# A change to a kernel

A Trainium2 kernel in raw Bass. Each change is traced through the code before it is run; then its result is given, and at the end why.

## The inputs

From the reference program:

~~~python
D_MODEL = 1024
BATCH = 1
SEQ = 256
DEPTH = 2
HEAD_DIM = 64
POOL_WIDTH = D_MODEL // 4
POOL_WINDOWS = (2, 4, 8, 16)
N_POOL_GROUPS = len(POOL_WINDOWS)
POOL_GC = POOL_WIDTH // N_POOL_GROUPS
ATTN_WIDTH = D_MODEL - POOL_WIDTH
N_ATTN_HEADS = ATTN_WIDTH // HEAD_DIM
DIL_PATTERNS = ((128, 1), (512, 4), (2048, 16))
HEADS_PER_PATTERN = N_ATTN_HEADS // len(DIL_PATTERNS)
ROT_DIM = HEAD_DIM // 4
ROPE_THETA = 500000.0
BLK = 128
D_FF = 4 * D_MODEL
PLE_DIM = 256
EPS = 1e-6
DEPTH_2 = 1
GRID_W = 64
CTX_LEN = 256
DN_HEADS = 4
DN_DK = 128
DN_DV = 128
DN_KEY = DN_HEADS * DN_DK
DN_VAL = DN_HEADS * DN_DV
DN_CONV = 3
CHUNK = 64
SC_WIDTH = 512
SC_CONV = 3
FN_GROUPS = 4
FN_GROUP_DIM = 128
FN_WIDTH = FN_GROUPS * FN_GROUP_DIM
N_BRANCH = 3
D_FF_2 = ((8 * D_MODEL // 3 + 255) // 256) * 256
IN_SIZES = (2 * DN_KEY + DN_VAL, DN_VAL, 4 * DN_HEADS, 3 * SC_WIDTH, FN_WIDTH)
N_IN = 2 * DN_KEY + DN_VAL + DN_VAL + 4 * DN_HEADS + 3 * SC_WIDTH + FN_WIDTH
def setup_inputs(seed=0):
    out = dict(first_inputs(seed))
    for name, value in second_inputs(seed + 1).items():
        if name != "x":
            out[name + "_2"] = value
    return out
def setup_inputs(seed=0):
    import zlib
    import numpy as np
    out = dict(_drawn_inputs(seed))
    spreads = {}
    factors = {'norm1': 4.89,
     'pool_scale': 5.317,
     'norm3': 200.0,
     'ctx_2': 34.408,
     'c_ctx_2': 52.512,
     'norm1_g_2': 6.743,
     'dn_onorm_g_2': 178.795,
     'b_gate_2': 8.0,
     'norm2_g_2': 64.0,
     'final_g_2': 28.112,
     'norm2': 7.203,
     'dn_a_log_2': 3.393,
     'dn_dt_bias_2': 3.375,
     'w_fn_out_2': 3.956}
    for name, (base, spread) in spreads.items():
        noise = np.random.default_rng([zlib.crc32(name.encode()), seed]).standard_normal(out[name].shape)
        drawn = base * np.exp(spread * noise) if base else spread * noise
        out[name] = jnp.asarray(drawn.astype(out[name].dtype))
    for name, factor in factors.items():
        out[name] = (out[name] * factor).astype(out[name].dtype)
    return out
~~~

## The kernel

This version passes the check below. Parts that the changes do not touch are left out, as marked.

~~~python
from contextlib import ExitStack
import numpy as np
import concourse.bass as bass
from concourse import mybir
F32 = mybir.dt.float32
F32R = mybir.dt.float32r
I32 = mybir.dt.int32
ALU = mybir.AluOpType
ACT = mybir.ActivationFunctionType
AX = mybir.AxisListType
P = 128
T = 256
# ... lines 13 to 15 left out
DEPTH = 2
HEAD = 64
GROUPS = ((128, 1), (512, 4), (2048, 16))
HPG = 4
POOL_WINDOWS = (2, 4, 8, 16)
ROT = HEAD // 4
THETA = 500000.0
FF = 4096
FF2 = 2816
DN_H = 4
GRID_W = 64
EPS = 1e-6
BIG = 1e30
LEVELS = 7
QSCALE = HEAD ** -0.5
TWO_PI = 2.0 * np.pi
MAGIC = 1.5 * 2.0 ** 23
PI_A = 6.28125
PI_B = 0.0019350051879882812
PI_C = float(TWO_PI - PI_A - PI_B)
RAW = 4
PIECES = 4
CH = 2048
PW = CH // 2
MOD_PAIRS = 6 * D // 512
MOD_CHUNKS = 2 * MOD_PAIRS
# ... lines 42 to 51 stand in the diff
        ("dft_cos", 2 * T), ("dft_nsin", 2 * T), ("dft_ch", 2 * P),
    ):
        out[name] = (at, width)
        at += width
    return out, at
def const_tables():
    cols, total = const_columns()
    a = np.zeros((P, total), np.float64)
    def put(name, v):
        s, w = cols[name]
        a[:, s:s + w] = v
    p = np.arange(P)[:, None]
# ... lines 64 to 81 stand in the diff
    put("mod_sum", p % 32 == np.arange(2)[None, :])
    put("ln_q", np.log(P ** -0.5))
    mask = np.zeros((P, 3, 384))
    for g, (window, dil) in enumerate(GROUPS):
        for qt in range(TT):
            k = np.arange(P * (qt + 1))[None, :]
            dist = p + P * qt - k
            ok = (dist >= 0) & (dist % dil == 0) & (dist // dil <= window // dil)
            mask[:, g, P * qt:P * qt + k.size] = np.where(ok, 0.0, -BIG)
    put("mask", mask.reshape(P, -1))
    t = np.arange(T)
    cnt = np.zeros((P, 2, T))
    for i in range(2):
        for h in range(2):
            cnt[HEAD * h:HEAD * (h + 1), i] = 1.0 / np.minimum(t + 1, POOL_WINDOWS[2 * i + h])
    put("inv_cnt", cnt.reshape(P, -1))
    put("cum0", p <= f)
    put("cum1", p >= f)
    put("up0", np.where(f >= p, BIG, -BIG))
    put("up1", np.where(f <= p, BIG, -BIG))
    put("lo0", np.where(f < p, -BIG, BIG))
    put("lo1", np.where(f > p, -BIG, BIG))
    sib = np.zeros((P, LEVELS, P))
    for l in range(LEVELS):
        sib[:, l] = (p >> (l + 1) == f >> (l + 1)) & (p >> l != f >> l)
    put("sib", sib.reshape(P, -1))
    tt = np.arange(TT)[None, :, None] * P + np.arange(P)[:, None, None]
    ang = TWO_PI * ((tt * t[None, None, :]) % T) / T
    put("dft_cos", (np.cos(ang) / np.sqrt(T)).reshape(P, -1))
    put("dft_nsin", (-np.sin(ang) / np.sqrt(T)).reshape(P, -1))
    ang = TWO_PI * ((p * f) % P) / P
    put("dft_ch", np.concatenate([np.cos(ang), np.sin(ang)], 1) / np.sqrt(P))
    return a.astype(np.float32)
# ... lines 115 to 119 left out
def vec_columns():
    out, at = {}, DEPTH * LV
# ... lines 122 to 138 left out
class Banks:
    def __init__(self, full, free):
        self.full, self.free = full, free
# ... lines 142 to 152 left out
    def filled(self, mm, bank):
        self.n_full[bank] += 1
        mm.then_inc(self.full[bank], 1)
    def bank(self, name):
        return self.uses[name]
    def wait_full(self, eng, name, nth=0):
        eng.wait_ge(self.full[self.uses[name]], self.fulls[name] + nth)
# ... lines 160 to 201 left out
    for at, entry in ((0, ("mod", 2 * j)), (2, ("mod", 2 * j + 1)), (3, ("modr", j)), (4, ("modc", j))):
        FFN_EXTRA[0].setdefault(16 + 4 * (j - 6) + at, []).append(entry)
ATT = [attention_order(layer) for layer in range(DEPTH)]
# ... lines 205 to 211 left out
class Stream:
    def __init__(self):
        self.chunks, self.at, self.split, self.direct = [], {}, {}, {}
    def add(self, name, src, n=CH, direct=False):
        self.at[name] = len(self.chunks)
# ... lines 217 to 223 left out
    def piece(self, name, half):
        return (2 * self.split[name] + half) % PIECES
    def pieces(self, name, half=0):
        return 2 * self.split[name] + half + 1
# ... lines 228 to 231 left out
def two_blocks(nc, a, out):
    K, NK = const_columns()
    V, ROWS_A, NV = vec_columns()
    with ExitStack() as ctx:
# ... lines 236 to 238 left out
        def S(name):
            if name not in sems:
                sems[name] = ctx.enter_context(nc.semaphore(name))
            return sems[name]
# ... lines 243 to 271 left out
        ps = [ctx.enter_context(nc.psum_tensor(f"bank{b}", [P, 512], F32)) for b in range(8)]
# ... lines 273 to 275 left out
        class Arena:
            def __init__(self, at=0):
                self.at = at
            def __call__(self, *shape):
                n = int(np.prod(shape))
# ... lines 281 to 285 left out
                elif len(shape) == 3:
                    v = v.rearrange("p (a b c) -> p a b c", a=shape[0], b=shape[1])
                return v
        def col(name, i=0, n=1):
            s = K[name][0] + i
            return kt[:, s:s + n]
        def vcol(name, i=0):
            return vec[:, V[name] + i:V[name] + i + 1]
        ident, ones = col("ident", 0, P), col("ones", 0, P)
        eps_col, lnq_col = col("eps"), col("ln_q")
# ... lines 296 to 358 left out
        st = Stream()
# ... lines 360 to 374 left out
        for layer in range(DEPTH):
# ... lines 376 to 378 left out
        def chunk(layer, s):
            if s < LAYER_CHUNKS:
                return layer, s
            return (layer + 1, s - LAYER_CHUNKS) if layer + 1 < DEPTH else ("post", s - LAYER_CHUNKS)
        def split_hi(act, name, halves=(0, 1)):
            n = st.width(name)
            for half in halves:
                slot = st.piece(name, half)
                if half == 0:
                    act.wait_ge(landed[st.slot(name)], st.loads(name))
                v = st.pieces(name, half) - PIECES
                if v > 0:
                    act.wait_ge(pieces_done, v)
                nc.scalar.activation(whi[:, slot, 0:n], raw[:, st.slot(name), n * half:n * (half + 1)],
                                     ACT.Copy).then_inc(hi_ready, 1)
        def split_lo(dve, name, halves=(0, 1)):
            n = st.width(name)
            for half in halves:
                slot = st.piece(name, half)
                dve.wait_ge(hi_ready, st.pieces(name, half))
                nc.vector.tensor_tensor(wlo[:, slot, 0:n], raw[:, st.slot(name), n * half:n * (half + 1)],
# ... lines 400 to 408 left out
        def project(pe, name, out_tile, kts, act_hi, act_lo, wait_act=None, first=True, last=True):
# ... lines 410 to 412 left out
            for half in range(2):
                slot = st.piece(name, half)
                pe.wait_ge(lo_ready, st.pieces(name, half))
                for m in range(ms):
                    bank, c = out_tile(m)
                    o = ps[bank][:, c:c + T]
                    for k in range(kp):
                        f = half * kp + k
# ... lines 421 to 423 left out
                        mm = three(pe, o, whi[:, slot, at:at + P], wlo[:, slot, at:at + P],
                                   act_hi[f], act_lo[f],
                                   start=first and half == 0 and k == 0 and c == 0,
                                   stop=last and half == 1 and k == kp - 1)
                mm.then_inc(pieces_done, 1)
        def project_rows(pe, name, first_bank, hi, lo, first, last, half_way):
            for half in range(2):
                slot = st.piece(name, half)
                pe.wait_ge(lo_ready, st.pieces(name, half))
                for n in range(2):
                    w = slice(512 * n, 512 * (n + 1))
                    for t in range(TT):
                        tok = slice(P * t, P * (t + 1))
                        mm = three(pe, ps[first_bank + 2 * n + t][:, :], hi[half][:, tok], lo[half][:, tok],
                                   whi[:, slot, w], wlo[:, slot, w], start=first and half == 0,
                                   stop=last and half == 1)
                    if last and half == 1 and n == 0:
                        mm.then_inc(half_way, 1)
                mm.then_inc(pieces_done, 1)
        def turn_rows(pe, use, bank, rows, c):
            b = banks.claim(pe, use, bank)
            for i in range(2):
                for t in range(TT):
                    at = P * (2 * (c % 2) + i)
                    mm = nc.tensor.transpose(ps[b][:, T * i + P * t:T * i + P * (t + 1)],
                                             rows[2 * (c // 2) + t][:, at:at + P], ident)
# ... lines 450 to 458 left out
        def project_tokens(pe, name, bank):
            for half in range(2):
                slot = st.piece(name, half)
                pe.wait_ge(lo_ready, st.pieces(name, half))
                for t in range(TT):
                    o = ps[bank][:, T * t:T * (t + 1)]
                    for k in range(4):
                        f = 4 * half + k
                        mm = three(pe, o, in_hi[f][:, P * t:P * (t + 1)], in_lo[f][:, P * t:P * (t + 1)],
                                   whi[:, slot, 256 * k:256 * (k + 1)], wlo[:, slot, 256 * k:256 * (k + 1)],
                                   start=half == 0 and k == 0 and t == 0, stop=half == 1 and k == 3)
                mm.then_inc(pieces_done, 1)
        def wide(v, n):
            return v.unsqueeze(1).broadcast_to([P, n, T])
# ... lines 473 to 478 left out
        def pair(b):
            return ps[b][:, :].rearrange("p (m t) -> p m t", m=2)
# ... lines 481 to 559 left out
        def pe_delta(pe, part, d_, take, fill):
# ... lines 561 to 567 left out
            for i in range(4 if lat else 2):
                pe.wait_ge(*told("sq", i + 1))
                b = C(f"l2{i}")
                F(nc.tensor.matmul(ps[b][:, :], ones, scr[i % 2], start=True, stop=True), b)
            pe.wait_ge(*told("g", 1))
            b = C("cum")
            for g in range(4):
                d, n = chunk_of(g)
                gg = d_.ba_g[:, n, 4 * d:4 * d + 4]
                nc.tensor.matmul(ps[b][:, 4 * g:4 * g + 4], col(f"cum{d}", 0, P), gg, start=True, stop=True)
                mm = nc.tensor.matmul(ps[b][:, 16 + 4 * g:20 + 4 * g], ones, gg, start=True, stop=True)
            F(mm, b)
            fill("norm")
            for n in range(TT):
                pe.wait_ge(*told("kn", 2))
                b = C(f"kt{n}")
                for hh in range(DN_H):
                    mm = nc.tensor.transpose(ps[b][:, P * hh:P * (hh + 1)], k_n[:, hh, P * n:P * (n + 1)], ident)
                F(mm, b)
                b = C(f"vt{n}")
                for hh in range(DN_H):
                    mm = nc.tensor.transpose(ps[b][:, P * hh:P * (hh + 1)], v_n[:, hh, P * n:P * (n + 1)], ident)
                F(mm, b)
            fill("tok")
            for i, g in enumerate(BY_CHUNK):
# ... lines 593 to 595 left out
                F(nc.tensor.matmul(ps[b][:, :], ones, g_X[:, g, :], start=True, stop=True), b)
# ... lines 597 to 612 left out
            for n in range(TT):
                pe.wait_ge(*told("P", n + 1))
                b = C(f"x0{n}")
                for hh in range(DN_H):
                    mm = nc.tensor.transpose(ps[b][:, P * hh:P * (hh + 1)], h4(g_A[:, 2 + n, :])[:, hh, :], ident)
                F(mm, b)
            fill("x0")
            for lv in range(1, LEVELS):
# ... lines 621 to 640 left out
                for n in range(TT):
                    pe.wait_ge(*told("N", 2 * (lv - 1) + n + 1))
                    b = C(f"t{lv}{n}")
                    for hh in range(DN_H):
                        mm = nc.tensor.transpose(ps[b][:, P * hh:P * (hh + 1)], h4(g_A[:, 2 + n, :])[:, hh, :], ident)
# ... lines 646 to 663 left out
            for step in range(2):
                for d in range(2):
                    g = group_of(d, step)
                    if lat or step == 1:
                        if step == 1:
                            pe.wait_ge(*told("state", d + 1))
                        elif lat:
# ... lines 671 to 716 left out
        def act_delta(act, part, d_, fill):
# ... lines 718 to 770 left out
            for n in range(TT):
                nc.scalar.activation(d_.rest(g_X, n), per_pair(ident), ACT.Copy).then_inc(S("dn_XI"), 1)
# ... lines 773 to 801 left out
        def dve_delta(dve, part, d_, fill):
# ... lines 803 to 871 left out
            for i, g in enumerate(BY_CHUNK):
# ... lines 873 to 878 left out
                nc.vector.tensor_tensor(h4(scr[1 + i % 2]), h4(scr[0]), all_heads(col(f"lo{d}", 0, P)), ALU.max).then_inc(
                    S("dn_dl"), 1)
                if lat:
                    nc.vector.tensor_tensor(h4(g_dec[:, g, :]), h4(scr[0]), all_heads(col(f"up{d}", 0, P)),
# ... lines 883 to 894 left out
            for n in range(TT):
                b = W(f"x0{n}")
                dve.wait_ge(*told("XI", n + 1))
                free(nc.vector.tensor_tensor(d_.other(g_X, n), per_pair(ident), ps[b][:, :].rearrange("p (h n s) -> p h n s", h=DN_H, s=2),
# ... lines 899 to 910 left out
            for lv in range(1, LEVELS):
                for n in range(TT):
                    b = W(f"z{lv}{n}")
                    free(nc.vector.tensor_tensor(h4(z_sm[:, n, :]), h4(ps[b][:, :]), all_heads(col("sib", P * lv, P)),
# ... lines 915 to 960 left out
        def pool_delta(pool, part, d_):
# ... lines 962 to 966 left out
            for g in range(4):
                d, n = chunk_of(g)
                g_v.tensor_tensor(h4(g_X[:, g, :]), all_heads(col(f"cum{d}", 0, P)),
                                  per_head(d_.ba_g[:, n, 4 * d:4 * d + 4]), ALU.mult).then_inc(S("dn_tg"), 1)
            for n in range(TT):
                g_v.tensor_copy(d_.rest(g_T, n), per_pair(ident))
            for n in range(TT):
# ... lines 974 to 976 left out
                g_v.tensor_tensor(h4(g_A[:, 2 + n, :]), h4(g_A[:, n, :]), all_heads(col("sib", 0, P)), ALU.mult)
                pool.drain().then_inc(S("dn_P"), 1)
                g_v.tensor_tensor(d_.other(g_T, n), per_pair(ident),
# ... lines 980 to 1004 left out
        L = Arena()
# ... lines 1006 to 1008 left out
        z_raw = [L(2, T) for _ in range(2)]
        z_cos = [L(2, T) for _ in range(2)]
        z_sin = [L(2, T) for _ in range(2)]
        tab_c, tab_s = L(T), L(T)
# ... lines 1013 to 1069 left out
        def _(pe):
            full = banks.filled
            tr = lambda o, x: nc.tensor.transpose(o, x, ident)
            def mod_columns(j):
                b = banks.bank(f"mod{j}")
                pe.wait_ge(S("mod_copied"), j + 1)
                for i in range(4):
                    mm = nc.tensor.matmul(ps[b][:, 2 * i:2 * i + 2], mod_rows[j % 4][:, P * i:P * (i + 1)],
                                          col("mod_sum", 0, 2), start=True, stop=True)
                full(mm, b)
# ... lines 1080 to 1093 left out
            def ctx_beta_alpha(take):
# ... lines 1095 to 1100 left out
                full(mm, b)
            def features_first(pair_names, src, arrived):
                for c in range(4):
# ... lines 1104 to 1109 left out
                    full(mm, b)
            take = ring(range(8))
            pe.wait_ge(S("consts"), 16)
            pe.wait_ge(S("rows_landed"), 16 * 2)
            b = banks.claim(pe, "vec", take())
            nc.tensor.transpose(ps[b][:, 0:ROWS_A], rows_ab[0:ROWS_A, 0:P], ident[0:ROWS_A, 0:ROWS_A])
            nb_rows = NV - ROWS_A
            full(nc.tensor.transpose(ps[b][:, ROWS_A:NV], rows_ab[0:nb_rows, P:2 * P], ident[0:nb_rows, 0:nb_rows]), b)
            pe.wait_ge(S("pos_ready"), 1)
            b = banks.claim(pe, "rows", take())
            nc.tensor.matmul(ps[b][:, 0:T], ones[0:1, :], pos_f, start=True, stop=True)
            full(nc.tensor.matmul(ps[b][:, T:T + 16], ones[0:1, :], dn_row, start=True, stop=True), b)
            features_first(lambda c: banks.claim(pe, f"x{c}", take()), in_tok,
                           lambda c: pe.wait_ge(S(f"x_landed{c // 2}"), 16) if c % 2 == 0 else None)
            for layer in range(DEPTH):
                W = lambda use: banks.wait_full(pe, (layer, use))
                low, high = ring([0, 1, 2, 3]), ring([4, 5, 6, 7])
                CL = lambda use: banks.claim(pe, (layer, use), low())
                C = lambda use: banks.claim(pe, (layer, use), high())
                wait = lambda name, n, per: pe.wait_ge(S(name), layer * per + n)
                def ssq(use, n, b):
                    wait("ssq_in", n, 3)
                    if n != 2:
                        mm = nc.tensor.matmul(ps[b][:, 0:T], ones, red, start=True, stop=True)
                    if n != 3:
                        for t in range(TT):
# ... lines 1136 to 1146 stand in the diff
                        b = CL(f"s{hd}")
                        lo, m = HEAD * (hd % 2), hd // 2
                        qh, kh = q_r[lo:lo + HEAD, m, :], k_r[lo:lo + HEAD, m, :]
                        nc.tensor.matmul(ps[b][:, 0:P], qh[:, 0:P], kh[:, 0:P], start=True, stop=True)
                        full(nc.tensor.matmul(ps[b][:, P:P + T], qh[:, P:T], kh, start=True, stop=True), b)
                for s in range(6):
                    b = C(f"qk{s}")
                    project(pe, (layer, s), lambda m: (b, T * m), KT, in_hi, in_lo,
                            (lambda f: wait("n1_act", f + 1, KT)) if s == 0 else None)
                    if s == 0:
                        wait("side_landed", 16 * 3, 16 * 3)
                        b = CL("p")
                        for k in range(2):
# ... lines 1160 to 1175 stand in the diff
                scores(1)
                b = C("u")
                project(pe, (layer, 8), lambda m: (b, T * m), KT, in_hi, in_lo)
                scores(2)
                for kind, x in ATT[layer]:
                    if kind == "T":
                        i = T_ORDER.index(x)
                        wait("prob_ready", i + 1, 12)
                        b = CL(f"pT{x}")
                        e = prob[:, x, :]
                        tr(ps[b][:, 0:P], e[:, 0:P])
                        tr(ps[b][:, P:2 * P], e[:, P:2 * P])
                        full(tr(ps[b][:, 2 * P:3 * P], e[:, 2 * P:3 * P]), b)
                    elif kind == "V":
                        n = V_ORDER.index(x)
                        wait("probT_ready", 2 * n + 2, 12)
                        wait("v_ready", x // 2 + 1, 3)
                        b = CL(f"pv{x}")
                        for i in range(2):
                            hd = 2 * x + i
                            pt = probT[:, T_ORDER.index(hd) % 4, :]
                            vh = v_t[:, :, HEAD * hd:HEAD * (hd + 1)]
                            o = ps[b][HEAD * i:HEAD * (i + 1), :]
                            nc.tensor.matmul(o[:, 0:T], vh[:, 0, :], pt[:, 0:T], start=True, stop=False,
                                             skip_group_check=True)
                            mm = nc.tensor.matmul(o[:, P:T], vh[:, 1, :], pt[:, T:T + P], start=False, stop=True,
                                                  skip_group_check=True)
                        full(mm, b)
                    elif kind == "v2":
                        b = C("v2")
                        project_tokens(pe, (layer, 9), b)
                    elif kind == "pool":
                        wait("pool_y", 1, 1)
                        b = CL("pool")
# ... lines 1210 to 1212 left out
                        full(mm, b)
                    elif kind == "mod":
                        mod_chunk(x, high)
                    elif kind == "modc":
                        mod_columns(x)
                    elif kind == "ctx":
# ... lines 1219 to 1221 left out
                    elif kind == "ba":
                        ctx_beta_alpha(low)
                todo = list(range(10, 46))
                def step():
# ... lines 1226 to 1232 left out
                    elif kind == "up":
# ... lines 1234 to 1236 left out
                        if j == SSQ2_AT:
                            ssq("ssq2", 2, C("ssq2"))
# ... lines 1239 to 1245 left out
                    for kind, x in FFN_EXTRA[layer].get(s, []):
                        if kind == "mod":
                            mod_chunk(x, high)
                        elif kind == "modc":
# ... lines 1250 to 1263 left out
                for c in range(4):
                    if c == 2:
                        ssq("ssq3", 3, banks.claim(pe, (layer, "ssq3"), 3))
# ... lines 1267 to 1271 left out
            def sum_tiles(b, src, signal, before, per):
                for k in range(KT):
                    if k % per == 0:
                        pe.wait_ge(S(signal), before + k // per + 1)
                    mm = nc.tensor.matmul(ps[b][:, 0:T], ones, src[:, k, :], start=k == 0, stop=k == KT - 1)
                full(mm, b)
            b = C("norm1")
            for k in range(KT):
# ... lines 1280 to 1284 left out
                mm = nc.tensor.matmul(ps[b][:, 0:T], ones, pre_x[:, k, :], start=k == 0, stop=k == KT - 1)
            full(mm, b)
# ... lines 1287 to 1297 left out
            for g in range(4):
                pe.wait_ge(S("fn_u"), g // 2 + 1)
                for t in range(TT):
                    b = C(f"fch{g}{t}")
                    full(nc.tensor.matmul(ps[b][:, 0:T], fn_u[g // 2][:, g % 2, P * t:P * (t + 1)], col("dft_ch", 0, T),
                                          start=True, stop=True), b)
            for i in range(2):
                pe.wait_ge(S("o_sq"), i + 1)
                b = C(f"onorm{i}")
                full(nc.tensor.matmul(ps[b][:, :], ones, scr[i], start=True, stop=True), b)
            for c in range(2):
                pe.wait_ge(S("fn_ch"), 4 * (c + 1))
                b = C(f"fpos{c}")
                for i in range(2):
                    for t in range(TT):
                        o = ps[b][:, T * i:T * (i + 1)]
                        nc.tensor.matmul(o, fn_ch[:, t, 2 * c + i, 0:P], col("dft_cos", T * t, T),
                                         start=t == 0, stop=False, skip_group_check=True)
                        mm = nc.tensor.matmul(o, fn_ch[:, t, 2 * c + i, P:2 * P], col("dft_nsin", T * t, T),
                                              start=False, stop=t == TT - 1, skip_group_check=True)
                full(mm, b)
# ... lines 1319 to 1359 left out
            for half in range(2):
                for t in range(TT):
                    c = 2 * half + t
                    pe.wait_ge(S("y_cols"), 4 * (half + 1))
                    b = C(f"y_out{c}")
                    for k in range(4):
                        mm = tr(ps[b][:, P * k:P * (k + 1)], h[:, 4 * half + k, P * t:P * (t + 1)])
                    full(mm, b)
        @block.scalar
        def _(act):
            full = lambda use: banks.wait_full(act, use)
# ... lines 1371 to 1386 left out
            b = full("vec")
# ... lines 1388 to 1399 left out
            for c in range(4):
                b = full(f"x{c}")
                nc.scalar.activation(h[:, 2 * c:2 * c + 2, :], pair(b), ACT.Copy)
# ... lines 1403 to 1409 left out
            for layer in range(DEPTH):
                W = lambda use: full((layer, use))
# ... lines 1412 to 1414 left out
                def norm_hi(name, at, ready, tiles=range(KT), to=all_hi):
                    for k in tiles:
                        ready(k)
                        nc.scalar.activation(to[k], h[:, k, :], ACT.Identity,
# ... lines 1419 to 1427 left out
                            act.drain()
                    if s == 3:
                        nc.scalar.activation(tok_rstd, tok_rstd, ACT.Ln, scale=1.0 / D, bias=eps_col)
                        act.drain()
                        nc.scalar.activation(tok_rstd, tok_rstd, ACT.Exp, scale=-0.5)
                        act.drain()
                        for t in range(TT):
                            nc.scalar.activation(in_tok[:, t, :], in_tok[:, t, :], ACT.Copy, scale=tok_rstd[:, t:t + 1])
                        act.drain().then_inc(S("ctx_scaled"), 1)
                split_hi(act, chunk(layer, 1))
                if layer == CTX_LAYER:
                    act.dma_start(in_tok, a["ctx_2"][0].rearrange("(t p) d -> p t d", p=P)).then_inc(S("ctx_landed"), 16)
                square_tiles()
                b = W("p")
                nc.scalar.activation(phi[:, :, :], pair(b), ACT.Copy).then_inc(S("p_hi"), 1)
                for s in range(6):
                    if s:
                        split_hi(act, chunk(layer, s + 1))
                    done(s)
                    if s == 1:
                        if layer == 0:
                            act.wait_ge(S("w_ba_landed"), 16)
                            nc.scalar.activation(ba_hi[:, :, :], w_ba[:, :, :], ACT.Copy).then_inc(S("w_ba_hi"), 1)
                        b = W("ssq1")
                        free(nc.scalar.activation(rstd_w[:, :], ps[b][:, 0:T + 4], ACT.Ln, scale=1.0 / D, bias=eps_col), b)
                        act.drain()
# ... lines 1454 to 1460 stand in the diff
                    act.drain().then_inc(S("z_raw"), 1)
                if layer == CTX_LAYER:
                    for c in range(4):
                        b = W(f"ctx{c}")
                        if c == 0:
                            act.wait_ge(S("mod_early"), 1)
                            wait("ssq_in", 1, 3)
                        for m in range(2):
                            k = 2 * c + m
                            ins = nc.scalar.activation(hc[:, k, :], ps[b][:, T * m:T * (m + 1)], ACT.Identity,
                                                       scale=gains[:, 1, k:k + 1], bias=modc[:, k, 1:2])
                        free(ins, b)
                        act.drain().then_inc(S("hc_ready"), 1)
                def values(c):
                    done((6, 7, 9)[c])
                    b = bank(f"v{c}")
                    for t in range(TT):
                        ins = nc.scalar.activation(v_t[:, t, 256 * c:256 * (c + 1)], ps[b][:, T * t:T * (t + 1)],
                                                   ACT.Copy, scale=rstd_w[:, T + 2 * t:T + 2 * t + 1])
                    free(ins, b)
                    act.drain().then_inc(S("v_ready"), 1)
                def exps(first, last):
                    for n in range(first, last):
                        hd = HEADS[n]
                        wait("max_ready", n + 1, 12)
                        g, batch, i = hd // HPG, n // 6, hd % 2
# ... lines 1487 to 1504 left out
                for kind, x in ATT[layer]:
# ... lines 1506 to 1516 left out
                    elif kind == "V":
                        b = W(f"pv{x}")
                        nc.scalar.activation(xhi[:, 2 + x, :], ps[b][:, 0:T], ACT.Copy).then_inc(S("cat_hi"), 1)
                    elif kind == "v2":
                        values(2)
                    elif kind == "pool":
# ... lines 1523 to 1528 left out
                    elif kind == "modr":
                        mod_copy(x)
                    elif kind == "conv":
# ... lines 1532 to 1540 left out
                def step():
# ... lines 1542 to 1551 left out
                    if kind == "up":
                        done(s)
                        b = bank(f"up{j}")
                        free(nc.scalar.activation(relu[j % 2], pair(b), ACT.Relu), b)
# ... lines 1556 to 1590 left out
                def next_input(c):
                    if layer + 1 < DEPTH:
# ... lines 1593 to 1596 left out
                for c in range(4):
# ... lines 1598 to 1603 left out
                    elif c < 3:
# ... lines 1605 to 1609 left out
            W = full
# ... lines 1611 to 1613 left out
            act.wait_ge(S("h1_ready"), 4 * DEPTH)
            nc.scalar.activation(h_sq, h[:, :, :], ACT.Square).then_inc(S("sq_tiles"), 1)
            rms(W("norm1"), T, 1.0 / D, rstd[:, :], bias=col("eps2")).then_inc(S("post_rstd"), 1)
# ... lines 1617 to 1634 left out
            def lat_copy(i):
# ... lines 1636 to 1641 left out
                if name == "fn":
                    free(nc.scalar.activation(fn_u[c], pair(b), ACT.Copy), b)
                    act.drain().then_inc(S("fn_u"), 1)
                elif name == "sc":
                    free(nc.scalar.activation((sc_b, sc_p)[c // 2][:, two, :], pair(b), ACT.Copy), b)
                    if c == 3:
                        act.drain().then_inc(S("sc_bc"), 1)
                else:
                    free(nc.scalar.activation(z_n[:, two, :], pair(b), ACT.Copy), b)
# ... lines 1651 to 1668 left out
            for c in range(2):
                b = W(f"fpos{c}")
                nc.scalar.activation(yhi[:, 2 * c:2 * c + 2, :], pair(b), ACT.Copy).then_inc(S("branch_hi"), 1)
# ... lines 1672 to 1707 left out
            for j in range(FF2 // 256):
# ... lines 1709 to 1713 left out
                free(nc.scalar.activation(ff_s[j % 2], pair(b), ACT.Silu), b)
# ... lines 1715 to 1744 left out
        def _(dve):
            v = nc.vector
            full = lambda use: banks.wait_full(dve, use)
# ... lines 1748 to 1762 left out
            def rotary_angles():
                turns = rstd_b[:, 0:T]
                v.tensor_scalar(turns, rope_s[:, :], 1.0 / TWO_PI, MAGIC, ALU.mult, ALU.add)
                dve.drain()
                v.tensor_scalar(turns, turns, MAGIC, None, ALU.subtract)
                for part in (PI_A, PI_B, PI_C):
                    dve.drain()
                    v.scalar_tensor_tensor(rope_s[:, :], turns, -part, rope_s[:, :], ALU.mult, ALU.add)
                dve.drain()
                v.tensor_scalar(rope_c[:, :], rope_s[:, :], np.pi / 2, None, ALU.add)
                dve.drain()
                v.tensor_scalar(turns, rope_c[:, :], np.pi, TWO_PI, ALU.is_gt, ALU.mult)
                dve.drain()
                v.tensor_tensor(rope_c[:, :], rope_c[:, :], turns, ALU.subtract)
# ... lines 1777 to 1781 left out
            def mod_sum(j):
                b = full(f"mod{j}")
# ... lines 1784 to 1804 left out
            b = full("rows")
            v.tensor_copy(dn_rows[:, :], ps[b][:, T:T + 16])
            free(v.tensor_scalar(rope_s[:, :], ps[b][:, 0:T], col("inv_freq"), None, ALU.mult), b)
            dve.drain().then_inc(S("rope_arg"), 1)
            rotary_angles()
            for k in range(KT):
                dve.wait_ge(S("n1_hi"), k + 1)
                v.scalar_tensor_tensor(in_lo[k], h[:, k, :], vec[:, k:k + 1], in_hi[k].bitcast(F32),
                                       ALU.mult, ALU.subtract).then_inc(S("n1_act"), 1)
                if k % 4 == 3:
                    split_lo(dve, (0, 0), (k // 4,))
            for layer in range(DEPTH):
                W = lambda use: full((layer, use))
                bank = lambda use: banks.bank((layer, use))
                wait = lambda name, n, per: dve.wait_ge(S(name), layer * per + n)
                done = lambda s: dve.wait_ge(pieces_done, st.pieces((layer, s), 1))
                gain = lambda at: vec[:, layer * LV + at:layer * LV + at + 1]
                def norm_lo(name, at, tiles=range(KT), hi=all_hi, lo=all_lo, before=0):
                    for k in tiles:
                        wait(name + "_hi", before + k + 1, KT)
                        v.scalar_tensor_tensor(lo[k], h[:, k, :], gain(at + k),
                                               hi[k].bitcast(F32), ALU.mult, ALU.subtract).then_inc(
                                                   S(name + "_act"), 1)
                def sum_squares(n):
                    wait("sq_ready", n, 3)
                    v.tensor_reduce(red, sq.rearrange("p k t -> p t k"), AX.X, ALU.add).then_inc(S("ssq_in"), 1)
                split_lo(dve, chunk(layer, 1))
                sum_squares(1)
                b = W("p")
                wait("p_hi", 1, 1)
# ... lines 1835 to 1842 stand in the diff
                    v.tensor_tensor(dst, z_sin[s % 2], z_cos[s % 2], ALU.add).then_inc(S("qk_ready"), 1)
                def maxima(first, last):
                    for n in range(first, last):
                        hd = HEADS[n]
                        b = W(f"s{hd}")
                        g, batch, i = hd // HPG, n // 6, hd % 2
                        mask = col("mask", 384 * g, 384)
                        v.tensor_tensor(prob[:, hd, 0:P], ps[b][:, 0:P], mask[:, 0:P], ALU.add)
                        ins = v.tensor_tensor_reduce(prob[:, hd, P:384], ps[b][:, P:384], mask[:, P:384], 1.0, -3e38,
                                                     ALU.add, ALU.max, mx[:, g, batch, i, 1:2])
                        dve.drain()
                        v.tensor_reduce(mx[:, g, batch, i, 0:1], prob[:, hd, 0:P], AX.X, ALU.max)
                        free(ins, b)
                        dve.drain()
                        v.tensor_scalar(nb[:, g, batch, i, :], mx[:, g, batch, i, :], -QSCALE, None,
                                        ALU.mult).then_inc(S("max_ready"), 1)
                        if n % 6 == 5:
                            greatest(batch)
                def greatest(batch):
                    flat = lambda x, g: x[:, g, batch].rearrange("p i q -> p (i q)")
                    v.tensor_tensor(top[:, batch], flat(mx, 0), flat(mx, 1), ALU.max)
                    dve.drain()
                    v.tensor_tensor(top[:, batch], top[:, batch], flat(mx, 2), ALU.max)
                    dve.drain()
                    for g in range(3):
                        v.tensor_tensor(flat(dm, g), flat(mx, g), top[:, batch], ALU.subtract)
# ... lines 1869 to 1890 left out
                for s in range(1, 6):
                    split_lo(dve, chunk(layer, s + 1))
                    if s == 1:
# ... lines 1894 to 1902 left out
                        v.tensor_tensor(tab_s, rope_s[:, :], rstd_w[:, 0:T], ALU.mult)
# ... lines 1904 to 1914 left out
                free(v.tensor_tensor(win[0][:, :, PADW:], pair(b), wide(rstd_w[:, 0:T], 2), ALU.mult), b)
# ... lines 1916 to 1921 left out
                for kind, x in ATT[layer]:
                    if kind == "modc":
                        mod_sum(x)
# ... lines 1925 to 1950 left out
                def step():
                    s = todo.pop(0)
                    kind, j = KIND.get(s, ("out", s - 10))
                    if kind == "out":
# ... lines 1955 to 1959 left out
                        free(v.tensor_tensor(hc_, hc_, pair(b), ALU.add), b)
# ... lines 1961 to 1974 left out
                    for kind, x in FFN_EXTRA[layer].get(s, []):
                        if kind == "modc":
                            mod_sum(x)
# ... lines 1978 to 1991 left out
                for c in range(4):
                    b = W(f"h3{c}")
                    hc_ = h[:, 2 * c:2 * c + 2, :]
                    free(v.tensor_tensor(hc_, hc_, pair(b), ALU.add), b)
# ... lines 1996 to 2004 left out
                def gate_in(c):
                    done(48 + c)
                    b = bank(f"gate{c}")
                    free(v.tensor_tensor(update[c], pair(b), wide(rstd[:, :], 2), ALU.mult), b)
                    dve.drain().then_inc(S("gate_in"), 1)
                def gated(c):
# ... lines 2011 to 2013 left out
                    free(v.tensor_tensor(update[c], update[c], pair(b), ALU.mult), b)
# ... lines 2015 to 2017 left out
                def next_input(c):
                    if layer + 1 < DEPTH:
# ... lines 2020 to 2034 left out
            W = full
# ... lines 2036 to 2049 left out
            def lat_fill():
# ... lines 2051 to 2055 left out
                if i and LAT_FILL[i - 1] in ("sc4", "sc5"):
# ... lines 2057 to 2062 left out
                    free(v.tensor_tensor(sc_p[:, s2, :], pair(b), sc_p[:, s2, :], ALU.mult), b)
# ... lines 2064 to 2073 left out
            for tap in (0, 2):
                for k in range(4):
                    x, y = grid(sc_p[:, k, :]), grid(sc_y[:, k, :])
                    to, of = (slice(1, GRID_W), slice(0, GRID_W - 1)) if tap == 0 else (slice(0, GRID_W - 1), slice(1, GRID_W))
                    v.scalar_tensor_tensor(y[:, :, to], x[:, :, of], vcol("sc_conv_w_2", 4 * tap + k), y[:, :, to],
# ... lines 2079 to 2090 left out
            for c in range(2):
                b = bank(f"fpos{c}")
                dve.wait_ge(S("branch_hi"), c + 1)
                free(v.tensor_tensor(ylo[:, 2 * c:2 * c + 2, :], pair(b), yhi[:, 2 * c:2 * c + 2, :].bitcast(F32),
# ... lines 2095 to 2101 left out
            for n in range(3):
# ... lines 2103 to 2112 left out
                for i in range(2):
# ... lines 2114 to 2116 left out
                    for c in (2 * i, 2 * i + 1):
                        b = bank(f"y{n}{c}")
                        s2 = slice(2 * c, 2 * c + 2)
                        if n == 0:
                            free(v.tensor_tensor(merged[:, s2, :], pair(b), gate[:, s2, :], ALU.mult), b)
                        else:
                            free(v.tensor_tensor(ff_s[c % 2], pair(b), gate[:, s2, :], ALU.mult), b)
# ... lines 2124 to 2144 left out
            for j in range(FF2 // 256):
# ... lines 2146 to 2153 left out
                free(v.tensor_tensor(ff_p[j % 2], ff_s[j % 2], pair(b), ALU.mult), b)
# ... lines 2155 to 2159 left out
                l += 1
                if j:
                    nxt(l)
                    l += 1
            for n in range(2):
                if n == 0:
                    dve.wait_ge(S("ffo_half"), 1)
                else:
                    done(l)
                free(v.tensor_copy(ffo_rows[2 * n + 1], ps[2 * n + 1][:, :]), 2 * n + 1)
                dve.drain().then_inc(S("ffo_dve"), 1)
            for c in range(4):
                residual(W(f"h5{c}"), c, 40)
            dve.wait_ge(S("post_rstd"), 4)
            for k in range(KT):
                v.scalar_tensor_tensor(h[:, k, :], h[:, k, :], vcol("final_g_2", k), rstd[:, :], ALU.mult,
                                       ALU.mult).then_inc(S("y_cols"), 1)
            for c in range(4):
                if c % 2 == 1:
                    b = W(f"y_out{c}")
                    free(v.tensor_copy(y_rows[:, c % 2, 512 * (c // 2):512 * (c // 2 + 1)], ps[b][:, :]), b)
                    dve.drain().then_inc(S(f"y_rows{c // 2}"), 1)
        @block.gpsimd
        def _(pool):
            g = nc.gpsimd
            g.memset(mod_cond[:, :, :], 0.0)
# ... lines 2186 to 2191 stand in the diff
                pool.wait_ge(S("tab_ready"), layer + 1)
                for s in range(6):
                    pool.wait_ge(S("z_raw"), layer * 6 + s + 1)
                    if s >= 2:
                        pool.wait_ge(S("qk_ready"), layer * 6 + s - 1)
                    g.tensor_tensor(z_cos[s % 2], z_raw[s % 2], wide(tab_c, 2), ALU.mult).then_inc(S("z_cos"), 1)
                pool.wait_ge(S("u_ready"), layer + 1)
                for n in range(4):
                    sh = 1 << n
                    g.tensor_tensor(win[n + 1][:, :, PADW:], win[n][:, :, PADW:], win[n][:, :, PADW - sh:PADW + T - sh],
                                    ALU.add)
                    pool.drain()
                cnt = col("inv_cnt", 0, 2 * T).rearrange("p (i t) -> p i t", i=2)
                for n in range(4):
                    i, e = n // 2, slice(HEAD * (n % 2), HEAD * (n % 2 + 1))
                    g.tensor_tensor(win[n + 1][e, i, PADW:], win[n + 1][e, i, PADW:], cnt[e, i, :], ALU.mult)
                pool.drain()
                for n in range(4):
                    i, e = n // 2, slice(HEAD * (n % 2), HEAD * (n % 2 + 1))
                    g.tensor_tensor(win[0][e, i, PADW:], win[n + 1][e, i, PADW:], win[0][e, i, PADW:], ALU.subtract)
                pool.drain().then_inc(S("pool_y"), 1)
                if layer == CTX_LAYER:
                    pool_delta(pool, "ctx", D_CTX)
            for c in range(3):
                pool.wait_ge(S("h1_ready"), 4 * (DEPTH - 1) + c + 1)
                for k in range(2 * c, 2 * c + 2):
                    g.tensor_scalar(pre_x[:, k, :], h[:, k, :], final_g[:, 1, k:k + 1], None, ALU.mult)
                pool.drain()
                g.tensor_tensor(pre_x[:, 2 * c:2 * c + 2, :], pre_x[:, 2 * c:2 * c + 2, :], h[:, 2 * c:2 * c + 2, :],
                                ALU.mult).then_inc(S("post_sq"), 1)
            pool_delta(pool, "lat", D_LAT)
        @block.sync
        def _(sp):
            def slot_free(n):
                if n < RAW:
                    return
                before = st.chunks[n - RAW][0]
                if before in st.split:
                    sp.wait_ge(lo_ready, st.pieces(before, 1))
                else:
                    sp.wait_ge(direct_done, st.direct[before] + 1)
            def load(n):
                name, src, size = st.chunks[n]
                slot_free(n)
                dst = raw[:, n % RAW, 0:size].rearrange("p (k n) -> p k n", k=src.shape[1])
                sp.dma_start(dst, src).then_inc(landed[n % RAW], 16)
# ... lines 2238 to 2244 stand in the diff
                    sp.wait_ge(S("side_free"), layer + 1)
                    sp.dma_start(p_tok, a["p"][layer, 0].rearrange("(t q) d -> q t d", q=P)).then_inc(S("side_landed"), 16)
                    for i in range(2):
                        e = slice(HEAD * i, HEAD * (i + 1))
                        sp.dma_start(pool_w[e, :, e], a["pool_w"][layer].rearrange("(i s) c d -> s c i d", s=2)[i]).then_inc(
                            S("side_landed"), 16)
                else:
                    load(n)
            for c in range(2):
                sp.wait_ge(S(f"y_rows{c}"), 2)
                sp.dma_start(out[0].rearrange("(t p) d -> p t d", p=P)[:, :, 512 * c:512 * (c + 1)],
                             y_rows[:, :, 512 * c:512 * (c + 1)]).then_inc(S("stored"), 16)
            sp.wait_ge(S("stored"), 32)
_INS = ["x", "p", "positions", "w_in", "pool_w", "w_out", "w_up", "w_down", "w_gate", "w_ple", "ctx_2", "w_mod_2", "w_in_2",
        "w_dn_out_2", "w_sc_out_2", "w_fn_out_2", "w_gate_2", "w_o_2", "w_ffn_in_2", "w_ffn_out_2"]
def kernel(**inputs):
    import concourse.bacc as bacc
    from concourse.bass_utils import run_bass_kernel_spmd
    arrays = {name: np.ascontiguousarray(inputs[name]) for name in _INS}
    rows = [np.asarray(inputs[n])[l] for l in range(DEPTH) for n, _ in LAYER_VECS]
    rows += [np.asarray(inputs[n]) for n, _ in TILE_A + TILE_B]
    arrays["vec_rows"] = np.concatenate([r.reshape(-1, P) for r in rows], 0)
    arrays["dn_row"] = np.concatenate([np.asarray(inputs[n]).reshape(1, -1) for n in ("dn_a_log_2", "dn_dt_bias_2")], 1)
    arrays["consts"] = const_tables()
    nc = bacc.Bacc("TRN2", target_bir_lowering=False, num_devices=1, dynamic_dma_scratch_size=1024)
    aps = {n: nc.dram_tensor("in_" + n, v.shape, mybir.dt.from_np(v.dtype), kind="ExternalInput").ap()
# ... lines 2271 to 2275 left out
~~~

## The check

Each version is built for the chip and then run in the instruction-level simulator with its race detector on. The run must end, and the outputs must be finite and agree with the reference within bounds. A version can fail by a data race, a semaphore race, a deadlock, NaN or inf, wrong values, a read of memory that it has not written, or a refusal by the build. The simulator fills memory that was never written with NaN and refuses most reads of bytes that still belong to an earlier tile.

## Change 1, to the kernel above

~~~diff
--- before.py
+++ after.py
@@ -42,10 +42,11 @@
 LAYER_CHUNKS = 52
 UPS = FF // 256
 SSQ2_AT = 3
+ROPE_MOVES = 16 * 4
 def const_columns():
     at, out = 0, {}
     for name, width in (
-        ("ident", P), ("ones", P), ("rot", P), ("eps", 1), ("ln_q", 1), ("eps2", 1), ("even", 1), ("inv_freq", 1), ("pad", 1), ("mod_sum", 2),
+        ("ident", P), ("ones", P), ("eps", 1), ("ln_q", 1), ("eps2", 1), ("even", 1), ("inv_freq", 1), ("pad", 1), ("mod_sum", 2),
         ("mask", 3 * 384), ("inv_cnt", 2 * T),
         ("cum0", P), ("cum1", P), ("up0", P), ("up1", P), ("lo0", P), ("lo1", P),
         ("sib", P * LEVELS),
@@ -64,18 +65,12 @@
     f = np.arange(P)[None, :]
     put("ident", p == f)
     put("ones", 1.0)
-    rot = np.zeros((P, P))
     half = ROT // 2
     inv = np.zeros((P, 1))
     for m in range(P):
         d = m % HEAD
-        if d < half:
-            rot[m + half, m] = -1.0
-        elif d < ROT:
-            rot[m - half, m] = 1.0
         if d < ROT:
-            inv[m, 0] = np.float32(THETA) ** np.float32(-2.0 * (d % half) / ROT)
-    put("rot", rot)
+            inv[m, 0] = (-1.0 if d < half else 1.0) * np.float32(THETA) ** np.float32(-2.0 * (d % half) / ROT)
     put("inv_freq", inv)
     put("eps", EPS)
     put("eps2", EPS * EPS)
@@ -1136,11 +1131,6 @@
                             mm = nc.tensor.matmul(ps[b][:, T + 2 * t:T + 2 * t + 2], red[:, P * t:P * (t + 1)],
                                                   ones[:, 0:2], start=True, stop=True)
                     full(mm, b)
-                def rotate(s):
-                    wait("z_raw", s + 1, 6)
-                    b = CL(f"rot{s}")
-                    full(nc.tensor.matmul(ps[b][:, :], col("rot", 0, P),
-                                          z_raw[s % 2].rearrange("p m t -> p (m t)"), start=True, stop=True), b)
                 def scores(n):
                     for hd in HEADS[4 * n:4 * n + 4]:
                         wait("qk_ready", 2 * (hd // HPG) + 2, 6)
@@ -1160,16 +1150,13 @@
                             for t in range(TT):
                                 mm = tr(ps[b][:, T * k + P * t:T * k + P * (t + 1)], p_tok[:, t, P * k:P * (k + 1)])
                         full(mm, b)
-                    else:
-                        if s == 1:
-                            ssq("ssq1", 1, CL("ssq1"))
-                        rotate(s - 1)
+                    elif s == 1:
+                        ssq("ssq1", 1, CL("ssq1"))
                     if s == 4 and layer == CTX_LAYER:
                         features_first(lambda c: CL(f"ctx{c}"), in_tok,
                                        lambda c: pe.wait_ge(S("ctx_scaled"), 1) if c == 0 else None)
                 b = C("v0")
                 project_tokens(pe, (layer, 6), b)
-                rotate(5)
                 scores(0)
                 b = C("v1")
                 project_tokens(pe, (layer, 7), b)
@@ -1454,7 +1441,7 @@
                         nc.scalar.activation(rstd_w[:, :], rstd_w[:, :], ACT.Exp, scale=-0.5).then_inc(S("rstd_1"), 1)
                     if s >= 2:
                         wait("z_cos", s - 1, 6)
-                        W(f"rot{s - 2}")
+                        act.wait_ge(S("z_turned"), ROPE_MOVES * (layer * 6 + s - 1))
                     if layer == CTX_LAYER:
                         ctx_rows(s)
                     free(nc.scalar.activation(z_raw[s % 2], pair(bank(f"qk{s}")), ACT.Copy), bank(f"qk{s}"))
@@ -1835,8 +1822,8 @@
                 free(v.tensor_tensor(plo[:, :, :], pair(b), phi[:, :, :].bitcast(F32), ALU.subtract), b)
                 dve.drain().then_inc(S("p_act"), 1)
                 def rotated(s):
-                    b = W(f"rot{s}")
-                    free(v.tensor_tensor(z_sin[s % 2], pair(b), wide(tab_s, 2), ALU.mult), b)
+                    dve.wait_ge(S("z_turned"), ROPE_MOVES * (layer * 6 + s + 1))
+                    v.tensor_tensor(z_sin[s % 2], z_sin[s % 2], wide(tab_s, 2), ALU.mult)
                     dve.drain()
                     wait("z_cos", s + 1, 6)
                     dst = (k_r, q_r)[s % 2][:, 2 * (s // 2):2 * (s // 2) + 2, :]
@@ -2186,6 +2173,8 @@
             g.memset(pool_w[:, :, :], 0.0)
             for x in win:
                 g.memset(x[:, :, 0:PADW], 0.0)
+            for x in z_sin:
+                g.memset(x, 0.0)
             pool.drain().then_inc(S("side_free"), 1)
             pool.wait_ge(S("tables"), 16)
             for layer in range(DEPTH):
@@ -2238,7 +2227,19 @@
             sp.dma_start(kt[:, 0:first_tables], a["consts"][:, 0:first_tables]).then_inc(S("consts"), 16)
             sp.dma_start(rows_ab[0:ROWS_A, 0:P], a["vec_rows"][0:ROWS_A, :]).then_inc(S("rows_landed"), 16)
             sp.dma_start(rows_ab[0:NV - ROWS_A, P:2 * P], a["vec_rows"][ROWS_A:NV, :]).then_inc(S("rows_landed"), 16)
+            def turn_halves(layer, s):
+                sp.wait_ge(S("z_raw"), layer * 6 + s + 1)
+                if layer or s >= 2:
+                    sp.wait_ge(S("qk_ready"), layer * 6 + s - 1)
+                half = ROT // 2
+                for i in range(2):
+                    for to, of in ((0, half), (half, 0)):
+                        to, of = HEAD * i + to, HEAD * i + of
+                        sp.dma_start(z_sin[s % 2][to:to + half], z_raw[s % 2][of:of + half]).then_inc(S("z_turned"), 16)
+            turns = {st.at[layer, 0] + s + 6: (layer, s) for layer in range(DEPTH) for s in range(6)}
             for n, (name, _, _) in enumerate(st.chunks):
+                if n in turns:
+                    turn_halves(*turns[n])
                 if name in [(layer, 0) for layer in range(DEPTH)]:
                     layer = name[0]
                     load(n)
~~~

### Trace

1. The hunks in order.
- Constants: `ROPE_MOVES = 16 * 4` is added and column group `rot` leaves `kt`.
- Tables: the `rot` matrix goes. `inv_freq` is negative for d < 8.
- PE: `rotate(s)` and both its calls go, and with them the uses `rot{s}` of the low ring.
- ACT: `W(f"rot{s - 2}")` becomes a wait on `z_turned`.
- DVE: `rotated(s)` waits on `z_turned` and multiplies `z_sin[s % 2]` in place.
- Pool: both `z_sin` buffers are memset to 0 before `side_free`.
- SP: `turn_halves` makes four DMAs per (layer, s) from `z_raw[s % 2]` to `z_sin[s % 2]`, each adding 16 to `z_turned`. They are placed at chunk index at[layer,0]+s+6.

2. Arithmetic of the rotation. The old matmul gave, for column m, -z[m+8] where d < 8 and +z[m-8] where 8 <= d < 16. The new moves, for i = 0, copy partitions 8..15 to 0..7 and 0..7 to 8..15. For i = 1 they copy 72..79 to 64..71 and 64..71 to 72..79. The missing sign must come from the table: a negative `inv_freq` gives a negative angle, whose sine is negated and whose cosine is unchanged. The range reduction rounds the turns to nearest, so it works for either sign. The `rope_c` correction subtracts 2π only when the value exceeds π, and a reduced angle of at least -π plus π/2 needs no lower correction. The values agree.

3. Rows d = 16..63. No DMA writes them. `inv_freq` is 0 there, so the sine table is 0. The new memset supplies finite bytes, and 0 * 0 stays 0 through the in-place multiply. Is the memset ordered before the first DMA? Pool does `pool.drain().then_inc(S("side_free"), 1)` after it, and SP waits `S("side_free")`, layer + 1, when it loads chunk (0,0), six indices before turn 0. That closes it for layer 0. Whether other arenas overlay `z_sin` between layers is in omitted lines.

4. Removed bank uses. `rot{s}` was claimed and filled by PE, waited for by ACT and DVE, and freed by DVE. The claim, fill, both waits and the free all go together. The remaining CL claims are computed from the ring. ACT's old wait protected `z_raw[s % 2]` against the PE read of s-2. The DMA reads need the same protection, now meant to come from `ROPE_MOVES * (layer * 6 + s - 1)`: at s = 2 in layer 0 that is 64, turn 0 alone.

5. Operand legality. Each DMA has SBUF on both sides, 8 partitions by 2 by 256, with partitions only in dim 0, and is issued from SP. It does no cast or transpose. The multiply has two SBUF inputs from the same base partition as before, and `tab_s` spans all partitions. Nothing illegal appears. The column shift of 128 keeps fp32 alignment.

6. Deadlock question: can SP stall at a turn while ACT needs a later chunk? At index at+s+6 SP waits for `z_raw` s+1. ACT makes it after `split_hi(act, chunk(layer, s + 1))` and `done(s)`, which need chunks up to s+1, already loaded if the indices are consecutive. `qk_ready` s-1 needs `rotated(s-2)`, which is older still. SP is always several chunks ahead, so no cycle shows in the printed lines.

7. Reuse of `z_sin`. Turn s overwrites the slot of s-2. SP waits `qk_ready` at layer*6+s-1, which counts `rotated(0..s-2)` as done, and the increment sits on the add that reads `z_sin`. For layer 1, s = 0 the count is 5, which covers s = 4 of layer 0 in slot 0; s = 1 gives 6, covering s = 5. The reuse is ordered.

8. Semaphore `z_turned`, first trips in layer 0.
- Turn 0: SP waits `z_raw >= 1`, with no `qk_ready` wait, then issues four DMAs (nominal total 64).
- Turn 1: SP waits `z_raw >= 2`, with no `qk_ready` wait because of `if layer or s >= 2`, then issues four more (total 128).
- DVE in `rotated(0)`: wait for 64.

Does anything hold turn 1 until turn 0 has landed? `z_raw` 2 comes from ACT at s = 1, where `if s >= 2:` skips the `z_turned` wait. SP waits on no `z_turned` value. Between the turns SP does `load(at+6)`, whose `slot_free` asks `lo_ready` for the chunk four earlier, (0,2) if indices are consecutive. DVE does that split at the top of its loop at s = 1, before the `tab_s` line that `rotated(0)` depends on. So that wait can pass before `rotated(0)`, and it does not observe turn 0's completion. Nothing printed orders the two groups.

9. Consequence. The Trainium skill's DMA page says a DMA's 16 is the sum of increments from up to 16 engines finishing independently, that an HWDGE DMA on k engines has 16-k written at once, and that two DMAs in flight on one semaphore can meet a wait meant for the first. Here each move has 8 partitions, so k is 8 and 8 of its 16 come immediately. With turn 0 at, for example, 56 and turn 1's early 8 added, the value is 64 while a half of turn 0 is still in flight. The page also says that completion is not FIFO per issuing engine, so the common SP queue does not close this.

10. Middle and last trips. Turn s+1 waits `qk_ready` s, which means `rotated(s-1)`, and `z_raw` s+2, which on ACT needs only `z_turned >= 64*s`. Neither covers turn s. For s = 3, turns 3 and 4 can be in flight together while DVE waits for 256. At s = 4 and 5 in layer 1 the same holds: 11*64 = 704 can be met by parts of turn 5. ACT's waits have the same weakness: its s = 2 wait for 64 may pass with turn 0 still reading `z_raw[0]`, which ACT then overwrites.

11. Other semaphores for comparison. `side_landed` and `rows_landed` are waited for only at the full total of a batch, and weight loads use one `landed` per slot. `z_turned` is waited for at an intermediate total while the next batch may already increment it. Keeping two slots of data on one counter is the difference.

12. Weighing. Arithmetic, zeros, buffer reuse and operands hold. The fault is the shared counter: the wait for 64 in `rotated(0)` can be met by increments of turn 1. The possible stale read of `z_sin` or early overwrite of `z_raw` follows from this, so the semaphore race is the first expected report, with a plain data race as the alternative label.

Verdict before the run: it fails with a semaphore race (chance of passing: 8 in 100).

### Result

The version failed with a semaphore race.

~~~text
SemaphoreRace: DVE (I-11837) waits for semaphore $194 z_turned >= 64, which can be met by SP (I-14385) (incremented it to 16), SP (I-14386) (incremented it to 32), SP (I-14387) (incremented it to 48), SP (I-14388) (incremented it to 64) and also by SP (I-14387) (incremented it to 48), SP (I-14388) (incremented it to 64), SP (I-14392) (incremented it to 80), SP (I-14393) (incremented it to 96): on hardware the wait may pass after either.
~~~

## Trying a fix

Step 8 found this fault. The 64 that DVE waits for in `rotated(0)` should be I-14385 to I-14388, turn 0, but I-14392 and I-14393 belong to turn 1. ACT's wait shares the counter. One semaphore per `s % 2` suffices, since the `qk_ready` and `z_raw` waits order turn s+2 after both waits.

~~~diff
--- before.py
+++ after.py
@@ -1442,5 +1442,5 @@
                     if s >= 2:
                         wait("z_cos", s - 1, 6)
-                        act.wait_ge(S("z_turned"), ROPE_MOVES * (layer * 6 + s - 1))
+                        act.wait_ge(S(f"z_turned{s % 2}"), ROPE_MOVES * (layer * 3 + s // 2))
                     if layer == CTX_LAYER:
                         ctx_rows(s)
@@ -1823,5 +1823,5 @@
                 dve.drain().then_inc(S("p_act"), 1)
                 def rotated(s):
-                    dve.wait_ge(S("z_turned"), ROPE_MOVES * (layer * 6 + s + 1))
+                    dve.wait_ge(S(f"z_turned{s % 2}"), ROPE_MOVES * (layer * 3 + s // 2 + 1))
                     v.tensor_tensor(z_sin[s % 2], z_sin[s % 2], wide(tab_s, 2), ALU.mult)
                     dve.drain()
@@ -2236,5 +2236,6 @@
                     for to, of in ((0, half), (half, 0)):
                         to, of = HEAD * i + to, HEAD * i + of
-                        sp.dma_start(z_sin[s % 2][to:to + half], z_raw[s % 2][of:of + half]).then_inc(S("z_turned"), 16)
+                        sp.dma_start(z_sin[s % 2][to:to + half], z_raw[s % 2][of:of + half]).then_inc(
+                            S(f"z_turned{s % 2}"), 16)
             turns = {st.at[layer, 0] + s + 6: (layer, s) for layer in range(DEPTH) for s in range(6)}
             for n, (name, _, _) in enumerate(st.chunks):
~~~

Each counter receives three turns per layer, so turn s ends at 64 * (layer * 3 + s // 2 + 1), and ACT's count for turn s-2 is 64 * (layer * 3 + s // 2). The next turn on either counter is issued only after both waits have passed. One more semaphore is needed. The remaining risk is a fault hidden so far, likely in left-out arena overlays of `z_sin` or in the bank order without `rot{s}`; passing stays clearly the likelier outcome. Chance of passing: 83 in 100.

The patched version passed the check.

The run confirms that the two counters, one per `s % 2`, remove the reported race, and no second fault shows in the simulator; the patched version was not run on a chip. The patch cures the fault at the waits of both DVE and ACT. It keeps all 24 moves per layer and two turns in flight, at the cost of one more semaphore. ACT's hunk was not tested alone. The forecast's overlays of `z_sin` were a guess at left-out lines.

## Why change 1 failed

The rule is in the Trainium skill's DMA page: two DMAs in flight sharing a semaphore can meet a wait meant for the first, and completion is not FIFO per issuing engine. Where a wait counts DMA increments, an uncounted increment is safe only when it is ordered after the wait or after the increments that the wait counted.

Before the change one PE matmul per turn filled `rot{s}`, and `W(f"rot{s}")` waited on that bank's own count.

By the page a chip is harmed too: DVE could multiply rows of `z_sin` that have not arrived (not run).

The trace in hindsight. The forecast was right. Step 8 decided it, and step 9 adds the skill's rule; its 56 + 8 = 64 holds, since 8 partitions give k = 8. The recounts of step 10 hold: 256 for `rotated(3)` and 704 for layer 1, s = 4.

In step 9, "a half of turn 0" is too much if it is read as half of the turn's rows: at 56, 8 of the 32 increments that follow data are missing, a quarter of the turn.

Step 10 also named ACT's wait for 64 before it overwrites `z_raw[0]`. The message does not show that wait; the patched version moves it to the per-slot counters, where it is exact. Steps 6 and 8 assume consecutive chunk indices and step 3 leaves overlays open, all in left-out lines. The patched version's pass settles, in the simulator, the doubts about zeros, sign and deadlock.

To carry over. When engine work is replaced by batches of DMAs that count on one semaphore, check for each intermediate wait whether the next batch is ordered after that wait, or after the increments that the wait counts; if it is ordered after neither, the total does not say whose data landed.
